# A change to a kernel

A Trainium2 kernel in Tile for eight cores. Each change is traced through the code before it is run; then its result is given, and at the end why.

## The reference

~~~python
import math
import jax, jax.numpy as jnp
from jax import lax
import numpy as np
D_MODEL = 1024
BATCH = 1
SEQ = 512
DEPTH = 1
LRU_HEADS = 8
LRU_BLOCK = D_MODEL // 8
D_LRU = LRU_HEADS * LRU_BLOCK
CONV_GROUPS = 4
D_CONV = CONV_GROUPS * (D_MODEL // 8)
D_MIX = D_LRU + D_CONV
D_IN = 2 * D_LRU + 3 * D_CONV
IN_SPLITS = (D_LRU, 2 * D_LRU, 2 * D_LRU + D_CONV, 2 * D_LRU + 2 * D_CONV)
LRU_CONV_W = 4
LRU_PADS = ((LRU_CONV_W - 1, 0), (0, LRU_CONV_W - 1))
LRU_C = 8.0
SHORT_CONV_W = 3
PEER_HEADS = 8
PEER_QDIM = 256
PEER_HALF = PEER_QDIM // 2
N_KEYS = 128
N_EXPERTS = N_KEYS * N_KEYS
PEER_TOPK = 16
PEER_CHUNK = 128
LN_EPS = 1e-5
RMS_EPS = 1e-6
ALPHA = (2.0 * DEPTH) ** 0.25
BETA = (8.0 * DEPTH) ** -0.25
kernel_name = "hymba_griffin_shortconv_peer_encoder_block"
def layer_norm(x, g, b):
    xf = x.astype(jnp.float32)
    mu = jnp.mean(xf, axis=-1, keepdims=True)
    var = jnp.mean(jnp.square(xf - mu), axis=-1, keepdims=True)
    y = (xf - mu) * lax.rsqrt(var + LN_EPS) * g.astype(jnp.float32) + b.astype(jnp.float32)
    return y.astype(x.dtype)
def rms_norm(x, g):
    xf = x.astype(jnp.float32)
    y = xf * lax.rsqrt(jnp.mean(jnp.square(xf), axis=-1, keepdims=True) + RMS_EPS) * g.astype(jnp.float32)
    return y.astype(x.dtype)
def depthwise_conv(x, w, pad):
    c = x.shape[-1]
    return lax.conv_general_dilated(
        x, w[:, None, :].astype(x.dtype), window_strides=(1,), padding=[pad],
        dimension_numbers=("NWC", "WIO", "NWC"), feature_group_count=c)
def block_diag_linear(x, w, b):
    bsz, s, d = x.shape
    xh = x.reshape(bsz, s, LRU_HEADS, LRU_BLOCK)
    y = jnp.einsum("bshi,hij->bshj", xh, w.astype(x.dtype)).reshape(bsz, s, d)
    return y + b.astype(x.dtype)
def _linear_recurrence_combine(left, right):
    a_l, b_l = left
    a_r, b_r = right
    return a_l * a_r, a_r * b_l + b_r
def rg_lru(xc, w_a, b_a, w_x, b_x, lam, reverse):
    r = jax.nn.sigmoid(block_diag_linear(xc, w_a, b_a).astype(jnp.float32))
    i = jax.nn.sigmoid(block_diag_linear(xc, w_x, b_x).astype(jnp.float32))
    log_a = -LRU_C * r * jax.nn.softplus(-lam.astype(jnp.float32))
    a = jnp.exp(log_a)
    u = jnp.sqrt(-jnp.expm1(2.0 * log_a)) * (i * xc.astype(jnp.float32))
    if reverse:
        a = jnp.flip(a, axis=1)
        u = jnp.flip(u, axis=1)
    _, h = lax.associative_scan(_linear_recurrence_combine, (a, u), axis=1)
    if reverse:
        h = jnp.flip(h, axis=1)
    return h.astype(xc.dtype)
def peer(x, w_q, k1, k2, u_tab, v_tab):
    bsz, s, d = x.shape
    t = bsz * s
    xt = x.reshape(t, d)
    q = (xt @ w_q.astype(x.dtype)).reshape(t, PEER_HEADS, 2, PEER_HALF)
    s1 = jnp.einsum("thd,kd->thk", q[:, :, 0], k1.astype(x.dtype)).astype(jnp.float32)
    s2 = jnp.einsum("thd,kd->thk", q[:, :, 1], k2.astype(x.dtype)).astype(jnp.float32)
    v1, i1 = lax.top_k(s1, PEER_TOPK)
    v2, i2 = lax.top_k(s2, PEER_TOPK)
    cand_s = (v1[..., :, None] + v2[..., None, :]).reshape(t, PEER_HEADS, PEER_TOPK * PEER_TOPK)
    cand_i = (i1[..., :, None] * N_KEYS + i2[..., None, :]).reshape(t, PEER_HEADS, PEER_TOPK * PEER_TOPK)
    top_s, pos = lax.top_k(cand_s, PEER_TOPK)
    idx = jnp.take_along_axis(cand_i, pos, axis=-1)
    g = jax.nn.softmax(top_s, axis=-1)
    n_blocks = t // PEER_CHUNK
    e_per_tok = PEER_HEADS * PEER_TOPK
    xb_all = xt.reshape(n_blocks, PEER_CHUNK, d)
    ib_all = idx.reshape(n_blocks, PEER_CHUNK, e_per_tok)
    gb_all = g.reshape(n_blocks, PEER_CHUNK, e_per_tok).astype(x.dtype)
    def expert_block(args):
        xb, ib, gb = args
        u = u_tab[ib].astype(x.dtype)
        act = jax.nn.gelu(jnp.einsum("cd,ced->ce", xb, u), approximate=False)
        v = v_tab[ib].astype(x.dtype)
        return jnp.einsum("ce,ced->cd", gb * act, v)
    y = lax.map(expert_block, (xb_all, ib_all, gb_all))
    return y.reshape(bsz, s, d)
def setup_float32(seed: int = 0) -> dict:
    key = jax.random.key(0)
    ks = jax.random.split(key, 28)
    f32 = jnp.float32
    L = DEPTH
    def nrm(k, shape, scale):
        return jax.random.normal(k, shape, f32) * scale
    a0 = jax.random.uniform(ks[10], (L, 2, D_LRU), f32, minval=0.9, maxval=0.999)
    p = a0 ** (1.0 / LRU_C)
    lam = jnp.log(p) - jnp.log1p(-p)
    return {
        "x": nrm(ks[0], (BATCH, SEQ, D_MODEL), 1.0),
        "ln_emb_g": 1.0 + nrm(ks[1], (D_MODEL,), 0.02),
        "ln_emb_b": nrm(ks[2], (D_MODEL,), 0.02),
        "w_in": nrm(ks[3], (L, D_MODEL, D_IN), D_MODEL ** -0.5),
        "lru_conv_w": nrm(ks[4], (L, 2, LRU_CONV_W, D_LRU), LRU_CONV_W ** -0.5),
        "lru_conv_b": nrm(ks[5], (L, 2, D_LRU), 0.01),
        "lru_wa": nrm(ks[6], (L, 2, LRU_HEADS, LRU_BLOCK, LRU_BLOCK), LRU_BLOCK ** -0.5),
        "lru_ba": nrm(ks[7], (L, 2, D_LRU), 0.01),
        "lru_wx": nrm(ks[8], (L, 2, LRU_HEADS, LRU_BLOCK, LRU_BLOCK), LRU_BLOCK ** -0.5),
        "lru_bx": nrm(ks[9], (L, 2, D_LRU), 0.01),
        "lru_lambda": lam,
        "conv_w": nrm(ks[11], (L, SHORT_CONV_W, D_CONV), SHORT_CONV_W ** -0.5),
        "norm_lru_g": 1.0 + nrm(ks[12], (L, D_LRU), 0.02),
        "norm_conv_g": 1.0 + nrm(ks[13], (L, D_CONV), 0.02),
        "w_out": nrm(ks[14], (L, D_MIX, D_MODEL), BETA * D_MIX ** -0.5),
        "ln1_g": 1.0 + nrm(ks[15], (L, D_MODEL), 0.02),
        "ln1_b": nrm(ks[16], (L, D_MODEL), 0.02),
        "peer_wq": nrm(ks[17], (L, D_MODEL, PEER_HEADS * PEER_QDIM), D_MODEL ** -0.5),
        "peer_k1": nrm(ks[18], (L, N_KEYS, PEER_HALF), PEER_HALF ** -0.5),
        "peer_k2": nrm(ks[19], (L, N_KEYS, PEER_HALF), PEER_HALF ** -0.5),
        "peer_u": nrm(ks[20], (L, N_EXPERTS, D_MODEL), D_MODEL ** -0.5),
        "peer_v": nrm(ks[21], (L, N_EXPERTS, D_MODEL), BETA),
        "ln2_g": 1.0 + nrm(ks[22], (L, D_MODEL), 0.02),
        "ln2_b": nrm(ks[23], (L, D_MODEL), 0.02),
    }
def reference_float32(x, ln_emb_g, ln_emb_b, w_in, lru_conv_w, lru_conv_b, lru_wa, lru_ba, lru_wx, lru_bx,
              lru_lambda, conv_w, norm_lru_g, norm_conv_g, w_out, ln1_g, ln1_b,
              peer_wq, peer_k1, peer_k2, peer_u, peer_v, ln2_g, ln2_b):
    h = layer_norm(x, ln_emb_g, ln_emb_b)
    for l in range(DEPTH):
        z = h @ w_in[l].astype(h.dtype)
        xr, gate, cb, cc, cx = jnp.split(z, IN_SPLITS, axis=-1)
        lru = None
        for d, pad in enumerate(LRU_PADS):
            xc = depthwise_conv(xr, lru_conv_w[l, d], pad) + lru_conv_b[l, d].astype(xr.dtype)
            hd = rg_lru(xc, lru_wa[l, d], lru_ba[l, d], lru_wx[l, d], lru_bx[l, d],
                        lru_lambda[l, d], reverse=(d == 1))
            lru = hd if lru is None else lru + hd
        y_lru = jax.nn.gelu(gate) * lru
        y_conv = cb * depthwise_conv(cc * cx, conv_w[l], (1, 1))
        mix = jnp.concatenate([rms_norm(y_lru, norm_lru_g[l]),
                               rms_norm(y_conv, norm_conv_g[l])], axis=-1)
        h = layer_norm(ALPHA * h + mix @ w_out[l].astype(h.dtype), ln1_g[l], ln1_b[l])
        f = peer(h, peer_wq[l], peer_k1[l], peer_k2[l], peer_u[l], peer_v[l])
        h = layer_norm(ALPHA * h + f, ln2_g[l], ln2_b[l])
    return h
_drawn_inputs = setup_float32
def setup_float32(seed=0):
    import zlib
    import numpy as np
    out = dict(_drawn_inputs(seed))
    spreads = {}
    factors = {'lru_ba': 20.279, 'lru_bx': 6.741, 'norm_conv_g': 2.694, 'ln2_g': 7.967, 'ln2_b': 8.217}
    for name, (base, spread) in spreads.items():
        noise = np.random.default_rng([zlib.crc32(name.encode()), seed]).standard_normal(out[name].shape)
        drawn = base * np.exp(spread * noise) if base else spread * noise
        out[name] = __import__('jax').numpy.asarray(drawn.astype(out[name].dtype))
    for name, factor in factors.items():
        out[name] = (out[name] * factor).astype(out[name].dtype)
    return out
def setup_inputs():
    return {k: jnp.asarray(v).astype(jnp.bfloat16) for k, v in setup_float32(0).items()}
def reference(**inputs):
    out = reference_float32(**{k: v.astype(jnp.float32) for k, v in inputs.items()})
    return jax.tree.map(lambda v: v.astype(jnp.bfloat16), out)
~~~

## The kernel

This version passes the check below. Parts that the changes do not touch are left out, as marked.

~~~python
from contextlib import ExitStack
import concourse.bass as bass
import concourse.tile as tile
from concourse import mybir
from concourse.masks import make_identity
AF = mybir.ActivationFunctionType
ALU = mybir.AluOpType
AX = mybir.AxisListType
F32 = mybir.dt.float32
BF = mybir.dt.bfloat16
I32 = mybir.dt.int32
U32 = mybir.dt.uint32
# ... lines 13 to 16 left out
def input_shard_spec():
    return {
# ... lines 19 to 28 left out
        "peer_u": (None, C8, None),
        "peer_v": (None, C8, None),
    }
def kernel(tc, ins, outs):
    nc = tc.nc
    out = outs[0]
    V, A, P, T = nc.vector, nc.scalar, nc.gpsimd, nc.tensor
    pid = nc.sync.partition_id()
    D = nc.sync.dma_start
    es = ExitStack()
    es.enter_context(tc.manual_schedule())
    P0 = es.enter_context(tc.sbuf_pool(name="p0", bufs=1))
# ... lines 41 to 43 left out
    def sm(name):
        return PS.tile([128, 512], F32, name=name, tag="sm", bufs=2)
    def tp(name, n=1024):
        return PS.tile([128, n], BF, name=name, tag="tp", bufs=2)
    identf = P0.tile([128, 128], F32, name="identf")
    identb = P0.tile([128, 128], BF, name="identb")
    onesf = P0.tile([128, 128], F32, name="onesf")
    onesb = P0.tile([128, 1], BF, name="onesb")
    mhalf = P0.tile([128, 8], F32, name="mhalf")
    sel64 = P0.tile([128, 64], BF, name="sel64")
    f64 = P0.tile([128, 64], F32, name="f64")
    f32_ = P0.tile([128, 32], F32, name="f32")
    f16 = P0.tile([128, 16], F32, name="f16")
    pair2 = P0.tile([128, 2, 64], F32, name="pair2")
    pair4 = P0.tile([128, 4, 32], F32, name="pair4")
    sel32 = P0.tile([128, 32], BF, name="sel32")
    iotaI = P0.tile([128, 128], I32, name="iotaI")
    iota16 = P0.tile([128, 16], BF, name="iota16")
    hmask = P0.tile([128, 2], BF, name="hmask")
    yr = P0.tile([128, 8, 64], BF, name="yr")
    ycr = P0.tile([64, 8, 64], BF, name="ycr")
    str_ = P0.tile([128, 8, 2], F32, name="str")
    H1T = P0.tile([128, 8, 8, 64], BF, name="H1T")
    UT = P0.tile([128, 16, 8, 128], BF, name="UT")
    h1 = P0.tile([128, 512], F32, name="h1")
    hT = P0.tile([128, 2, 8, 64], BF, name="hT")
    h1c = P0.tile([128, 4, 256], F32, name="h1c")
    g2 = P0.tile([128, 256], BF, name="g2")
    b2 = P0.tile([128, 256], BF, name="b2")
    kk = P0.tile([128, 2, 128], BF, name="kk")
    kT = P0.tile([128, 2, 128], BF, name="kT")
    rq = es.enter_context(tc.sbuf_pool(name="wqp", bufs=1, side="right"))
    wq = rq.tile([128, 8, 2048], BF, name="wq")
    wqf = wq[:].rearrange("p a c -> p (a c)")
    rs = ExitStack()
    W = rs.enter_context(tc.sbuf_pool(name="wp", bufs=1, side="right"))
    g1 = W.tile([128, 512], BF, name="g1")
    b1 = W.tile([128, 512], BF, name="b1")
    wol = W.tile([128, 8, 1024], BF, name="wol")
    woc = W.tile([64, 8, 1024], BF, name="woc")
    hres = W.tile([128, 512], F32, name="hres")
    e1 = ExitStack()
    E = e1.enter_context(tc.sbuf_pool(name="early", bufs=1))
    make_identity(nc, identf[:])
# ... lines 88 to 104 stand in the diff
    D(out=VR[14:16, :], in_=ins["lru_lambda"][0])
    D(out=VR[16:17, :], in_=ins["norm_lru_g"][:, :])
    D(out=VR[17:20, 0:64], in_=ins["conv_w"][0])
    D(out=VR[20:21, 0:64], in_=ins["norm_conv_g"][:, :])
    wa = E.tile([128, 2, 128], BF, name="wa")
# ... lines 110 to 165 stand in the diff
        ps = tp("xps")
        for dt in range(8):
            T.transpose(ps[:, dt * 128:(dt + 1) * 128], xt[:, i, dt * 128:(dt + 1) * 128], identb[:])
        A.copy(xT[:, :, i * 128:(i + 1) * 128], ps[:].rearrange("p (a b) -> p a b", a=8))
        st = E.tile([128, 2, 6], F32, name="st", bufs=2)
        for s in range(2):
            V.bn_stats(st[:, s, :], xt[:, i, s * 512:(s + 1) * 512])
# ... lines 173 to 196 stand in the diff
            T.matmul(ps[0:n, :], wg[:, dt, c0:c0 + n], xT[:, dt, :], start=dt == 0, stop=False)
        return ps
    def zend(ps, c0, n):
# ... lines 200 to 214 stand in the diff
    T.transpose(vps2[:, 0:21], VR[:], identb[0:21, 0:21])
    VC = E.tile([128, 21], F32, name="VC")
    V.tensor_copy(VC[:], vps2[:, 0:21])
    def col(i, n=128):
        return VC[0:n, i:i + 1]
    hb = E.tile([128, 4], F32, name="hb")
    V.tensor_scalar(hb[:], VC[:, 10:14], 0.5, None, ALU.mult)
    dw = E.tile([128, 8, 128], BF, name="dw")
    for k in range(8):
        V.tensor_scalar(dw[:, k, :], identb[:], col(k), None, ALU.mult)
    spl = E.tile([128, 2], F32, name="spl")
    A.activation(spl[:], VC[:, 14:16], AF.Softplus, scale=-1.0)
    c4 = E.tile([128, 2], F32, name="c4")
    xrp = E.tile([128, 518], BF, name="xrp")
    P.memset(xrp[:, 0:3], 0.0)
# ... lines 230 to 237 stand in the diff
        for k in range(4):
            o = k + 3 * d
            T.matmul(ps[:], dw[:, d * 4 + k, :], xrp[:, o:o + 512], start=k == 0, stop=k == 3)
        if d == 0:
# ... lines 242 to 248 stand in the diff
    uu = th[:, 2:4, :]
    hh = a2
    pri = []
    for d in range(2):
        ps = mm("ri")
        T.matmul(ps[:], wa[:, d, :], xc[:, d, :], start=True, stop=True)
        A.activation(th[:, d, :], ps[:], AF.Tanh, scale=0.5, bias=hb[:, d:d + 1])
        A.activation(aa[:, d, :], th[:, d, :], AF.Exp, scale=c4[:, d:d + 1], bias=c4[:, d:d + 1])
        ps = mm("ri")
        T.matmul(ps[:], wx[:, d, :], xc[:, d, :], start=True, stop=True)
        pri.append(ps)
    for d in range(2):
        A.activation(th[:, 2 + d, :], pri[d][:], AF.Tanh, scale=0.5, bias=hb[:, 2 + d:3 + d])
    for d in range(2):
        V.scalar_tensor_tensor(a2[:, d, :], aa[:, d, :], -0.25, aa[:, d, :], ALU.mult, ALU.mult)
# ... lines 264 to 297 stand in the diff
    ys = E.tile([128, 8, 64], BF, name="ys")
    ysq = E.tile([128, 512], BF, name="ysq")
    V.tensor_tensor(yl[:], hh[:, 0, :], hh[:, 1, :], ALU.add)
    V.scalar_tensor_tensor(ys[:].rearrange("p a b -> p (a b)"), yl[:], col(16), gl[:], ALU.mult, ALU.mult)
    col1 = tc.collective(replica_groups=GROUPS, shared_outs=[yr[:], ycr[:], str_[:], H1T[:]], sems=4)
    cc = col1.__enter__()
    sy, sc_, sst, sh = cc.sems
# ... lines 305 to 319 stand in the diff
    inc_s = cc.remote_dma_broadcast_einops(str_[:], sts[:], remote_sem=sst, rearrange="R p S f -> S p R f")
# ... lines 321 to 351 stand in the diff
    V.tensor_scalar(hres[:], hres[:], ALPHA, None, ALU.mult)
    kps = tp("kps")
    for i in range(2):
        T.transpose(kps[:, i * 128:(i + 1) * 128], kk[:, i, :], identb[:])
    A.copy(kT[:], kps[:, 0:256].rearrange("p (a b) -> p a b", a=2))
    e1.close()
    L = es.enter_context(tc.sbuf_pool(name="late", bufs=1, reuse_waits="tile"))
    ACTT = L.tile([128, 16, 512], BF, name="ACTT")
# ... lines 360 to 367 stand in the diff
        for n in range(2):
            T.matmul(pc[n * 64:(n + 1) * 64, :], ycr[:, r, :], woc[:, r, n * 512:(n + 1) * 512], start=r == 0, stop=r == 7)
    for r in range(8):
        for n in range(2):
            T.matmul(pl[n * 64:(n + 1) * 64, :], yr[:, r, :], wol[:, r, n * 512:(n + 1) * 512], start=r == 0, stop=r == 7)
    st2 = W.tile([128, 2], F32, name="st2")
    V.tensor_reduce(st2[:], str_[:].rearrange("p r k -> p k r"), AX.X, ALU.add)
# ... lines 375 to 399 stand in the diff
    col1.__exit__(None, None, None)
    P.iota(iota[:], [[1, 128], [0, 16]], base=0, channel_multiplier=0, allow_small_or_imprecise_dtypes=True)
    for q in range(4):
        for ch in range(4):
            o = (q // 2) * 64 + ch * 16
            D(out=h1c[q * 32:q * 32 + 16, ch, :], in_=h1[o:o + 16, (q % 2) * 256:(q % 2) * 256 + 256])
# ... lines 406 to 413 stand in the diff
    FIN = M.tile([128, 4, 8, 256], BF, name="FIN")
    qhi = M.tile([128, 1024], BF, name="qhi")
    qlo = M.tile([128, 1024], BF, name="qlo")
    S = M.tile([128, 8, 128], F32, name="S")
    vv = M.tile([128, 8, 16], F32, name="vv")
    ii = M.tile([128, 8, 16], I32, name="ii")
    i_f = M.tile([128, 8, 16], BF, name="i_f")
    cd = M.tile([128, 4, 112], F32, name="cd")
    tv = M.tile([128, 4, 16], F32, name="tv")
    def q_part(qp, b):
        h4, hf = b // 2, b % 2
        for hg in range(2):
            o = ((b % 4) * 2 + hg) * 64
            c = (hg * 4 + h4) * 256 + hf * 128
            for dt in range(8):
                for w in range(2):
                    T.matmul(qp[:, o:o + 64], wq[:, dt, c:c + 128], hT[:, w, dt, :],
                             start=dt == 0 and w == 0, stop=dt == 7 and w == 1)
    def q_split(qp, n):
        s = slice(n * 512, (n + 1) * 512)
        A.copy(qhi[:, s], qp[:])
        V.tensor_tensor(qlo[:, s], qp[:], qhi[:, s], ALU.subtract)
    def scores(n):
        ps = mm("sc")
        for b in range(4):
            o = (n * 4 + b) * 128
            T.matmul(ps[:, b * 128:(b + 1) * 128], qhi[:, o:o + 128], kT[:, b % 2, :], start=True, stop=False)
            T.matmul(ps[:, b * 128:(b + 1) * 128], qlo[:, o:o + 128], kT[:, b % 2, :], start=False, stop=True)
# ... lines 442 to 452 stand in the diff
                        v1[:, :, 0:4].unsqueeze(3).to_broadcast([128, 2, 4, 16]),
                        v2.unsqueeze(2).to_broadcast([128, 2, 4, 16]), ALU.add)
        V.tensor_tensor(cd[:, hs, 64:112].rearrange("p h (a b) -> p h a b", a=12),
                        v1[:, :, 4:16].unsqueeze(3).to_broadcast([128, 2, 12, 4]),
                        v2[:, :, 0:4].unsqueeze(2).to_broadcast([128, 2, 12, 4]), ALU.add)
        V.scalar_tensor_tensor(cd[:, hs, :].bitcast(I32), cd[:, hs, :].bitcast(I32), -128,
                               iotaI[:, 0:112].unsqueeze(1).to_broadcast([128, 2, 112]),
                               ALU.bitwise_and, ALU.bitwise_or)
        for h in range(n * 2, n * 2 + 2):
            V.max(tv[:, h, 0:8], cd[:, h, :])
            V.match_replace(cd[:, h, :], tv[:, h, 0:8], cd[:, h, :], NEG)
            V.max(tv[:, h, 8:16], cd[:, h, :])
    qp = [mm("q0"), mm("q1")]
    for b in range(4):
        q_part(qp[0], b)
    q_split(qp[0], 0)
# ... lines 469 to 493 stand in the diff
    val = M.tile([128, 3, 64], BF, name="val")
    ex = M.tile([128, 4, 16], F32, name="ex")
    V.tensor_tensor(ex[:], tv[:], tv[:, :, 0:1].to_broadcast([128, 4, 16]), ALU.subtract)
    A.activation(ex[:], ex[:], AF.Exp)
    pos_ = M.tile([128, 64], I32, name="pos")
    pos = pos_[:]
    V.tensor_scalar(pos, tv[:].rearrange("p h k -> p (h k)").bitcast(I32), 127, None, ALU.bitwise_and)
    s4 = M.tile([128, 64], I32, name="s4")
    s2_ = M.tile([128, 64], I32, name="s2")
    am = M.tile([128, 64], BF, name="am")
    bm = M.tile([128, 64], I32, name="bm")
    bmf = M.tile([128, 64], BF, name="bmf")
    V.tensor_scalar(s4[:], pos, 4, None, ALU.arith_shift_right)
    V.tensor_scalar(s2_[:], pos, 2, None, ALU.arith_shift_right)
    V.scalar_tensor_tensor(am[:], s2_[:], -12.0, s4[:], ALU.add, ALU.max)
# ... lines 509 to 511 left out
    for w, (src, off) in enumerate(((am, 0), (bmf, 1))):
        eq = S[:].rearrange("p b k -> p (b k)").bitcast(BF)[:, w * 1024:w * 1024 + 1024].rearrange(
            "p (h k a) -> p h k a", h=4, k=16)
        V.tensor_tensor(eq, src[:].rearrange("p (h k) -> p h k", h=4).unsqueeze(3).to_broadcast([128, 4, 16, 16]),
                        iota16[:].unsqueeze(1).unsqueeze(1).to_broadcast([128, 4, 16, 16]), ALU.is_equal)
        V.tensor_tensor(eq, eq, i_f[:, off::2, :].unsqueeze(2).to_broadcast([128, 4, 16, 16]), ALU.mult)
        with nc.allow_low_precision(reason="sum with a single nonzero term, an integer below 128"):
            V.tensor_reduce(val[:, w, :].rearrange("p (h k) -> p h k", h=4), eq, AX.X, ALU.add)
    zz = M.tile([128, 4], F32, name="zz")
    V.tensor_reduce(zz[:], ex[:], AX.X, ALU.add)
    V.reciprocal(zz[:], zz[:])
    V.tensor_tensor(val[:, 2, :].rearrange("p (h k) -> p h k", h=4), ex[:],
                    zz[:].unsqueeze(2).to_broadcast([128, 4, 16]), ALU.mult)
# ... lines 525 to 530 stand in the diff
    ID = M.tile([128, 3, 64], BF, name="ID")
    V.tensor_copy(ID[:], ips[:, 0:192].rearrange("p (a b) -> p a b", a=3))
    def wqv_(o):
        return wqf[:, o * 2048:(o + 1) * 2048]
    onehot = {}
    def hot(ch):
        o1 = wqv_(ch % 2).rearrange("p (i t) -> p i t", t=16)
        o2 = wqv_(2 + ch % 2).rearrange("p (i t) -> p i t", t=16)
        ts = slice(ch * 16, (ch + 1) * 16)
        def bc(q):
            return ID[:, q, ts].unsqueeze(1).to_broadcast([128, 128, 16])
        V.tensor_tensor(o1, iota[:], bc(0), ALU.is_equal)
# ... lines 543 to 593 stand in the diff
                         start=j == 0, stop=j == 15)
    def vsend(ch, py):
        yo = M.tile([128, 1024], BF, name="yo", bufs=2)
        A.copy(yo[:, 0:512], py[0][:])
# ... lines 598 to 610 stand in the diff
        fin_inc[ch] = cc.remote_dma_broadcast_einops(FIN[:, ch, :, :], fo[:], remote_sem=sems[8 + ch],
                                                     repeat="R p f -> S p R f")
    ov = out[0].rearrange("(r c t) (q d) -> c q t r d", r=8, c=4, q=4)
    def store(ch):
# ... lines 615 to 637 stand in the diff
~~~

## The check

Each version is built for the chip and then run in the instruction-level simulator with its race detector on. The run must end, and the outputs must be finite and agree with the reference within bounds. A version can fail by a data race, a semaphore race, a deadlock, NaN or inf, wrong values, a read of memory that it has not written, or a refusal by the build. The simulator fills memory that was never written with NaN and refuses most reads of bytes that still belong to an earlier tile. Tile gives a tile its slot at its first write; tiles of one tag take their slots in the order in which the code first writes them, while other ready work may be reordered; a deadlock over slots is found when the kernel is built. The race detector takes semaphore waits and drains, with what follows from them, as order. Queue order serves between TensorE's matmuls and transposes, except in the row-tile case below; on another engine it does not order a compute instruction's write after an earlier compute instruction's read, whatever the distance. It also counts as data races, when nothing orders them, two engines on one PSUM bank and 32-partition quadrant, reads included; two matmuls from different row tiles of one tiling mode into one bank and quadrant; and two Pool instructions in which different Q7 cores both read or both write the same 16 partitions, the cores being counted from each operand's start partition. A wait on an engine's compute instruction covers its earlier compute instructions. Most reads of SBUF or PSUM bytes last written under another tensor's name are refused, padding included.

## Change 1, to the kernel above

~~~diff
--- before.py
+++ after.py
@@ -88,17 +88,22 @@
     V.tensor_copy(identb[:], identf[:])
     VG = E.tile([16, 128], BF, name="VG")
     VR = E.tile([21, 128], BF, name="VR")
-    V.memset(VR[:], 0.0)
     xt = E.tile([128, 4, 1024], BF, name="xt")
+    win = E.tile([128, 8, 448], BF, name="win")
+    wiv = ins["w_in"][0].rearrange("(a p) c -> p a c", p=128)
+    def x_load(i):
+        D(out=xt[:, i, :], in_=ins["x"][0, i * 128:(i + 1) * 128, :])
     D(out=VG[0:8, :], in_=ins["ln_emb_g"][:].rearrange("(r c) -> r c", r=8))
     D(out=VG[8:16, :], in_=ins["ln_emb_b"][:].rearrange("(r c) -> r c", r=8))
-    for i in range(4):
-        D(out=xt[:, i, :], in_=ins["x"][0, i * 128:(i + 1) * 128, :])
-    win = E.tile([128, 8, 448], BF, name="win")
-    wiv = ins["w_in"][0].rearrange("(a p) c -> p a c", p=128)
+    x_load(0)
+    x_load(1)
     D(out=win[:, :, 0:128], in_=wiv[:, :, bass.ds(pid * 128, 128)])
+    x_load(2)
+    x_load(3)
+    V.memset(VR[:], 0.0)
     D(out=VR[0:8, :], in_=ins["lru_conv_w"][0].rearrange("d k c -> (d k) c"))
-    D(out=win[:, :, 128:256], in_=wiv[:, :, bass.ds(pid * 128 + 1024, 128)])
+    for n, off in enumerate((2560, 3072)):
+        D(out=win[:, :, 256 + n * 64:320 + n * 64], in_=wiv[:, :, bass.ds(pid * 64 + off, 64)])
     D(out=VR[8:10, :], in_=ins["lru_conv_b"][0])
     D(out=VR[10:12, :], in_=ins["lru_ba"][0])
     D(out=VR[12:14, :], in_=ins["lru_bx"][0])
@@ -110,56 +115,94 @@
     wx = E.tile([128, 2, 128], BF, name="wx")
     D(out=wa[:], in_=ins["lru_wa"][0].rearrange("d h i j -> i (d h) j"))
     D(out=wx[:], in_=ins["lru_wx"][0].rearrange("d h i j -> i (d h) j"))
-    for n, off in enumerate((2560, 3072, 2048)):
-        D(out=win[:, :, 256 + n * 64:320 + n * 64], in_=wiv[:, :, bass.ds(pid * 64 + off, 64)])
+    D(out=win[:, :, 128:256], in_=wiv[:, :, bass.ds(pid * 128 + 1024, 128)])
+    D(out=win[:, :, 384:448], in_=wiv[:, :, bass.ds(pid * 64 + 2048, 64)])
     def bcast(t, ap, q):
         n = 1024 // q
         D(out=t[:], in_=ap.rearrange("(q c) -> q c", q=q).unsqueeze(1).to_broadcast([q, 128 // q, n]))
+    NW = 13
+    un = [wqf[:, j * 1024:(j + 1) * 1024] for j in range(NW)]
+    un += [P0.tile([128, 1024], BF, name=f"un{b}")[:] for b in range(16 - NW)]
+    def u_load(j):
+        D(out=un[j], in_=ins["peer_u"][0, j * 128:(j + 1) * 128, :])
+    def u_tile(j, eng):
+        ps = tp("ups")
+        for dt in range(8):
+            T.transpose(ps[:, dt * 128:(dt + 1) * 128], un[j][:, dt * 128:(dt + 1) * 128], identb[:])
+        src = ps[:].rearrange("p (a b) -> p a b", a=8)
+        if eng is A:
+            A.copy(UT[:, j, :, :], src)
+        else:
+            V.tensor_copy(UT[:, j, :, :], src)
+        if j % 2 and j < NW:
+            q_load(j // 2, 0)
+        if j == NW - 1:
+            for dt in range(NW // 2, 8):
+                q_load(dt, 0)
+            for dt in range(8):
+                q_load(dt, 1)
     xo = E.tile([128, 512], BF, name="xo")
-    for n in range(2):
-        D(out=xo[n * 64:(n + 1) * 64, :], in_=ins["x"][0, bass.ds(pid * 64, 64), n * 512:(n + 1) * 512])
     g0 = E.tile([128, 512], BF, name="g0")
     b0 = E.tile([128, 512], BF, name="b0")
-    bcast(g0, ins["ln_emb_g"][:], 2)
-    bcast(b0, ins["ln_emb_b"][:], 2)
+    for j in range(6):
+        u_load(j)
     D(out=kk[:, 0, :], in_=ins["peer_k1"][0])
     D(out=kk[:, 1, :], in_=ins["peer_k2"][0])
     D(out=woc[:], in_=ins["w_out"][0, 1024:1536, :].rearrange("(r p) d -> p r d", p=64))
-    D(out=wol[:], in_=ins["w_out"][0, 0:1024, :].rearrange("(r p) d -> p r d", p=128))
+    for n in range(2):
+        D(out=xo[n * 64:(n + 1) * 64, :], in_=ins["x"][0, bass.ds(pid * 64, 64), n * 512:(n + 1) * 512])
+    bcast(g0, ins["ln_emb_g"][:], 2)
+    bcast(b0, ins["ln_emb_b"][:], 2)
+    for n in range(2):
+        D(out=wol[:, n * 4:(n + 1) * 4, :],
+          in_=ins["w_out"][0, n * 512:(n + 1) * 512, :].rearrange("(r p) d -> p r d", p=128))
     bcast(g1, ins["ln1_g"][0], 2)
     bcast(b1, ins["ln1_b"][0], 2)
-    NU = 3
-    un = [P0.tile([128, 1024], BF, name=f"un{b}") for b in range(NU)]
-    def u_load(j):
-        D(out=un[j % NU][:], in_=ins["peer_u"][0, j * 128:(j + 1) * 128, :])
-    def u_tile(j):
-        ps = tp("ups")
-        for dt in range(8):
-            T.transpose(ps[:, dt * 128:(dt + 1) * 128], un[j % NU][:, dt * 128:(dt + 1) * 128], identb[:])
-        A.copy(UT[:, j, :, :], ps[:].rearrange("p (a b) -> p a b", a=8))
-        if j + NU < 16:
-            u_load(j + NU)
-    for j in range(NU):
+    for j in range(6, 16):
         u_load(j)
     wqv = ins["peer_wq"][0].rearrange("(a p) c -> p a c", p=128)
-    for q in range(4):
-        for hg in range(2):
-            D(out=wq[:, :, hg * 1024 + q * 256:hg * 1024 + q * 256 + 256],
-              in_=wqv[:, :, hg * 1024 + q * 256:hg * 1024 + q * 256 + 256])
+    def q_cols(t, dt, n):
+        return t[:, dt, :].rearrange("p (g n c) -> p g n c", g=2, n=2)[:, :, n, :]
+    def q_load(dt, n):
+        D(out=q_cols(wq[:], dt, n), in_=q_cols(wqv, dt, n))
     V.memset(onesf[:], 1.0)
     V.memset(onesb[:], 1.0)
     V.memset(mhalf[:], -0.5)
     P.iota(iotaI[:], [[1, 128]], base=0, channel_multiplier=0)
     P.iota(iota16[:], [[1, 16]], base=0, channel_multiplier=0, allow_small_or_imprecise_dtypes=True)
     P.memset(h1c[:], 0.0)
+    warm = P0.tile([128, 2], F32, name="warm")
+    V.memset(warm[:], 1.0)
+    A.activation(warm[:, 0:1], warm[:, 1:2], AF.Sqrt)
+    V.tensor_tensor(f64[:], identf[:, 0:64], identf[:, 64:128], ALU.add)
+    V.tensor_tensor(f32_[:], f64[:, 0:32], f64[:, 32:64], ALU.add)
+    V.tensor_tensor(f16[:], f32_[:, 0:16], f32_[:, 16:32], ALU.add)
+    V.tensor_copy(sel64[:], f64[:])
+    V.memset(sel32[:], 0.0)
+    V.tensor_copy(sel32[:, 0:16], f16[:])
+    V.tensor_scalar(pair2[:], f64[:].unsqueeze(1).to_broadcast([128, 2, 64]), 0.5, None, ALU.mult)
+    V.tensor_scalar(pair4[:], f32_[:].unsqueeze(1).to_broadcast([128, 4, 32]), 0.25, None, ALU.mult)
+    V.memset(hmask[:], 0.0)
+    V.memset(hmask[0:64, 0:1], 1.0)
+    V.memset(hmask[64:128, 1:2], 1.0)
     vps = tp("vps")
     T.transpose(vps[:, 0:16], VG[:], identb[0:16, 0:16])
-    GB = E.tile([128, 8, 3], BF, name="GB")
+    GB = E.tile([128, 8, 5], BF, name="GB")
     gb16 = E.tile([128, 8], BF, name="gb16")
     V.memset(GB[:], 0.0)
-    V.tensor_scalar(GB[:, :, 1], vps[:, 0:8], -1.0, None, ALU.mult)
-    V.tensor_copy(GB[:, :, 2], vps[:, 8:16])
+    V.tensor_scalar(GB[:, :, 2], vps[:, 0:8], -1.0, None, ALU.mult)
+    V.tensor_scalar(GB[:, :, 3], vps[:, 0:8], -1.0, None, ALU.mult)
+    V.tensor_copy(GB[:, :, 4], vps[:, 8:16])
     V.tensor_copy(gb16[:], vps[:, 0:8])
+    ones2 = E.tile([5, 128], BF, name="ones2")
+    V.memset(ones2[:], 0.0)
+    V.memset(ones2[0:2, :], 1.0)
+    wg = E.tile([128, 8, 448], BF, name="wg")
+    def wscale(c0, n):
+        P.tensor_tensor(wg[:, :, c0:c0 + n], win[:, :, c0:c0 + n],
+                        gb16[:].unsqueeze(2).to_broadcast([128, 8, n]), ALU.mult)
+    wscale(0, 128)
+    wscale(256, 128)
     mv = E.tile([128, 4, 2], F32, name="mv")
     xT = E.tile([128, 8, 512], BF, name="xT")
     for i in range(4):
@@ -173,24 +216,24 @@
         V.bn_aggr(mv[:, i, :], st[:])
     ve = E.tile([128, 4], F32, name="ve")
     V.tensor_scalar(ve[:], mv[:, :, 1], 1e-5, None, ALU.add)
-    st3 = E.tile([128, 4, 3], F32, name="st3")
-    P.tensor_tensor(st3[:, :, 0], ve[:], mhalf[:, 0:4], ALU.pow)
-    wg = E.tile([128, 8, 448], BF, name="wg")
-    def wscale(c0, n):
-        V.tensor_tensor(wg[:, :, c0:c0 + n], win[:, :, c0:c0 + n],
-                        gb16[:].unsqueeze(2).to_broadcast([128, 8, n]), ALU.mult)
-    wscale(0, 128)
-    V.tensor_copy(st3[:, :, 1], mv[:, :, 0])
-    V.tensor_tensor(st3[:, :, 2], ve[:], st3[:, :, 0], ALU.mult)
-    CB = E.tile([3, 448], BF, name="CB")
-    rowsb = E.tile([3, 512], BF, name="rowsb")
-    rowsf = E.tile([1, 512], F32, name="rowsf")
+    std = E.tile([128, 4], F32, name="std")
+    A.activation(std[:], ve[:], AF.Sqrt)
+    st5 = E.tile([128, 4, 5], BF, name="st5")
+    V.tensor_copy(st5[:, :, 2], mv[:, :, 0])
+    V.tensor_tensor(st5[:, :, 3], mv[:, :, 0], st5[:, :, 2], ALU.subtract)
+    rstd = E.tile([128, 4], F32, name="rstd")
+    V.reciprocal(rstd[:], std[:])
+    V.tensor_copy(st5[:, :, 0], rstd[:])
+    V.tensor_tensor(st5[:, :, 1], rstd[:], st5[:, :, 0], ALU.subtract)
+    V.tensor_copy(st5[:, :, 4], std[:])
+    CB = E.tile([5, 448], BF, name="CB")
+    rowsb = E.tile([5, 512], BF, name="rowsb")
     Rb = E.tile([128, 512], F32, name="Rb")
     def cproj(c0, n):
         ps = sm("cps")
         for dt in range(8):
-            T.matmul(ps[0:3, 0:n], GB[:, dt, :], win[:, dt, c0:c0 + n], start=dt == 0, stop=dt == 7)
-        A.copy(CB[:, c0:c0 + n], ps[0:3, 0:n])
+            T.matmul(ps[0:5, 0:n], GB[:, dt, :], win[:, dt, c0:c0 + n], start=dt == 0, stop=dt == 7)
+        A.copy(CB[:, c0:c0 + n], ps[0:5, 0:n])
     def zbegin(c0, n, name):
         ps = mm(name)
         for dt in range(8):
@@ -200,15 +243,13 @@
         T.matmul(ps[0:n, :], CB[:, c0:c0 + n], rowsb[:], start=False, stop=True)
         return ps
     cproj(0, 128)
+    rps = tp("rps")
+    for i in range(4):
+        T.transpose(rps[0:5, i * 128:(i + 1) * 128], st5[:, i, :], identb[:])
+    V.tensor_copy(rowsb[:], rps[0:5, 0:512])
     zx = zbegin(0, 128, "zx")
-    rps = sm("rps")
-    for i in range(4):
-        T.transpose(rps[0:3, i * 128:(i + 1) * 128], st3[:, i, :], identf[:])
-    A.copy(rowsf[:], rps[0:1, :])
-    V.tensor_copy(rowsb[:], rps[0:3, :])
-    wscale(128, 128)
     Rps = mm("Rps")
-    T.matmul(Rps[:], onesf[0:1, :], rowsf[:], start=True, stop=True)
+    T.matmul(Rps[:], ones2[:], rowsb[:], start=True, stop=True)
     zend(zx, 0, 128)
     A.copy(Rb[:], Rps[:])
     vps2 = tp("vps2")
@@ -230,8 +271,17 @@
     P.memset(xrp[:, 515:518], 0.0)
     V.tensor_tensor(xrp[:, 3:515], zx[:], Rb[:], ALU.mult)
     V.tensor_scalar(c4[:], spl[:], -4.0, None, ALU.mult)
+    cproj(128, 320)
+    zcx = zend(zbegin(256, 128, "zcx"), 256, 128)
     R2 = E.tile([64, 512], F32, name="R2")
     P.tensor_tensor(R2[:], Rb[0:64, :], Rb[0:64, :], ALU.mult)
+    wscale(128, 128)
+    wscale(384, 64)
+    A.activation(warm[:, 0:1], warm[:, 1:2], AF.Exp)
+    scr = win[:].rearrange("p a b -> p (a b)").bitcast(F32)
+    zcc = scr[0:64, 0:512]
+    pp = scr[0:64, 512:1026]
+    cvt = scr[0:64, 1030:1542]
     xc = E.tile([128, 2, 512], BF, name="xc")
     for d in range(2):
         ps = mm("cv")
@@ -242,7 +292,12 @@
             A.activation(xc[:, d, :], ps[:], AF.Identity, bias=col(8 + d))
         else:
             V.tensor_scalar(xc[:, d, :], ps[:], col(8 + d), None, ALU.add)
-    wscale(256, 192)
+    P.memset(pp[:, 0:1], 0.0)
+    P.memset(pp[:, 513:514], 0.0)
+    V.tensor_tensor(zcc, zcx[0:64, :], R2[:], ALU.mult)
+    V.tensor_tensor(pp[:, 1:513], zcx[64:128, :], zcc, ALU.mult)
+    V.tensor_scalar(cvt, pp[:, 0:512], col(17, 64), None, ALU.mult)
+    V.scalar_tensor_tensor(cvt, pp[:, 1:513], col(18, 64), cvt, ALU.mult, ALU.add)
     th = xt[:].rearrange("p a b -> p (a b)").bitcast(F32).rearrange("p (k t) -> p k t", k=4)
     aa = E.tile([128, 2, 512], F32, name="aa")
     a2 = E.tile([128, 2, 512], F32, name="a2")
@@ -264,34 +319,22 @@
         V.tensor_scalar(a2[:, d, :], a2[:, d, :], 0.25, 1e-30, ALU.add, ALU.max)
     for d in range(2):
         A.activation(a2[:, d, :], a2[:, d, :], AF.Sqrt)
-    cproj(128, 320)
-    zcx = zend(zbegin(256, 128, "zcx"), 256, 128)
     zg_ = zend(zbegin(128, 128, "zg"), 128, 128)
     zcb = zend(zbegin(384, 64, "zcb"), 384, 64)
-    scr = win[:].rearrange("p a b -> p (a b)").bitcast(F32)
-    zcc = scr[0:64, 0:512]
-    pp = scr[0:64, 512:1026]
-    cvt = scr[0:64, 1030:1542]
+    V.scalar_tensor_tensor(cvt, pp[:, 2:514], col(19, 64), cvt, ALU.mult, ALU.add)
     V.scalar_tensor_tensor(uu[:, 0, :], th[:, 2, :], 1.0, xc[:, 0, :], ALU.add, ALU.mult)
     V.scalar_tensor_tensor(uu[:, 1, :], th[:, 3, :], 1.0, xc[:, 1, :], ALU.add, ALU.mult)
-    V.memset(pp[:, 0:1], 0.0)
-    V.memset(pp[:, 513:514], 0.0)
-    V.tensor_tensor(zcc, zcx[0:64, :], R2[:], ALU.mult)
-    V.tensor_tensor(pp[:, 1:513], zcx[64:128, :], zcc, ALU.mult)
     zg = E.tile([128, 512], F32, name="zg")
     V.tensor_tensor(zg[:], zg_[:], Rb[:], ALU.mult)
     gl = zg
     A.activation(gl[:], zg[:], AF.Gelu_apprx_tanh)
-    P.tensor_scalar(cvt, pp[:, 0:512], col(17, 64), None, ALU.mult)
-    cv2 = E.tile([64, 512], F32, name="cv2")
-    for k in (1, 2):
-        P.tensor_scalar(cv2[:], pp[:, k:k + 512], col(17 + k, 64), None, ALU.mult)
-        P.tensor_tensor(cvt, cvt, cv2[:], ALU.add)
+    u_tile(0, A)
+    u_tile(1, A)
+    u_tile(2, A)
     V.tensor_tensor(uu[:, 0, :], uu[:, 0, :], a2[:, 0, :], ALU.mult)
     V.tensor_tensor_scan(hh[:, 0, :], aa[:, 0, :], uu[:, 0, :], 0.0, ALU.mult, ALU.add)
     V.tensor_tensor(uu[:, 1, :], uu[:, 1, :], a2[:, 1, :], ALU.mult)
     V.tensor_tensor_scan(hh[:, 1, ::-1], aa[:, 1, ::-1], uu[:, 1, ::-1], 0.0, ALU.mult, ALU.add)
-    V.tensor_tensor(zcc, zcb[0:64, :], Rb[0:64, :], ALU.mult)
     ycs = E.tile([64, 8, 64], BF, name="ycs")
     ycq = E.tile([64, 512], BF, name="ycq")
     yl = E.tile([128, 512], F32, name="yl")
@@ -305,15 +348,19 @@
     inc_y = cc.remote_dma_broadcast_einops(yr[:], ys[:], remote_sem=sy, rearrange="R p S f -> S p R f")
     V.tensor_tensor(yl[:], yl[:], gl[:], ALU.mult)
     A.activation(ysq[:], yl[:], AF.Square)
+    V.tensor_tensor(zcc, zcb[0:64, :], Rb[0:64, :], ALU.mult)
     V.scalar_tensor_tensor(ycs[:].rearrange("p a b -> p (a b)"), cvt, col(20, 64), zcc, ALU.mult, ALU.mult)
     inc_c = cc.remote_dma_broadcast_einops(ycr[:], ycs[:], remote_sem=sc_, rearrange="R p S f -> S p R f")
     V.tensor_tensor(cvt, cvt, zcc, ALU.mult)
     A.activation(ycq[:], cvt, AF.Square)
     sps = sm("sps")
-    for j in range(8):
-        for n in range(2):
-            o = sps[n * 64:(n + 1) * 64, :]
+    for n in range(2):
+        o = sps[n * 64:(n + 1) * 64, :]
+        for j in range(8):
             T.matmul(o[:, 2 * j:2 * j + 1], ysq[:, j * 64:(j + 1) * 64], onesb[:], start=True, stop=True)
+    for n in range(2):
+        o = sps[n * 64:(n + 1) * 64, :]
+        for j in range(8):
             T.matmul(o[:, 2 * j + 1:2 * j + 2], ycq[:, j * 64:(j + 1) * 64], onesb[0:64, :], start=True, stop=True)
     sts = E.tile([128, 8, 2], F32, name="sts")
     V.tensor_copy(sts[:], sps[:, 0:16].rearrange("p (a b) -> p a b", a=8))
@@ -321,31 +368,27 @@
     cc.wait_inc(sy, inc_y, acquire=[yr[:]])
     cc.wait_inc(sc_, inc_c, acquire=[ycr[:]])
     cc.wait_inc(sst, inc_s, acquire=[str_[:]])
-    V.tensor_tensor(f64[:], identf[:, 0:64], identf[:, 64:128], ALU.add)
-    V.tensor_tensor(f32_[:], f64[:, 0:32], f64[:, 32:64], ALU.add)
-    V.tensor_tensor(f16[:], f32_[:, 0:16], f32_[:, 16:32], ALU.add)
-    V.tensor_copy(sel64[:], f64[:])
-    V.memset(sel32[:], 0.0)
-    V.tensor_copy(sel32[:, 0:16], f16[:])
-    V.tensor_scalar(pair2[:], f64[:].unsqueeze(1).to_broadcast([128, 2, 64]), 0.5, None, ALU.mult)
-    V.tensor_scalar(pair4[:], f32_[:].unsqueeze(1).to_broadcast([128, 4, 32]), 0.25, None, ALU.mult)
-    V.memset(hmask[:], 0.0)
-    V.memset(hmask[0:64, 0:1], 1.0)
-    V.memset(hmask[64:128, 1:2], 1.0)
-    def ln_stats(pool, src, pair, name):
+    def ln_moments(pool, src, name):
         st = pool.tile([128, 6], F32, name=name + "s")
         V.bn_stats(st[:], src)
         m = pool.tile([128, 2], F32, name=name + "m")
         V.bn_aggr(m[:], st[:])
         V.scalar_tensor_tensor(m[:, 1:2], m[:, 0:1], m[:, 0:1], m[:, 1:2], ALU.mult, ALU.add)
+        return m
+    def ln_finish(pool, m, pair, name):
         ps = sm(name + "p")
         T.matmul(ps[:, 0:2], pair[:].rearrange("p a b -> p (a b)"), m[:], start=True, stop=True)
         r = pool.tile([128, 4], F32, name=name + "r")
         V.tensor_copy(r[:, 0:2], ps[:, 0:2])
         V.scalar_tensor_tensor(r[:, 2:3], r[:, 0:1], r[:, 0:1], r[:, 1:2], ALU.mult, ALU.subtract)
         V.tensor_scalar(r[:, 2:3], r[:, 2:3], -1.0, 1e-5, ALU.mult, ALU.add)
-        P.tensor_tensor(r[:, 3:4], r[:, 2:3], mhalf[:, 0:1], ALU.pow)
+        A.activation(r[:, 2:3], r[:, 2:3], AF.Sqrt)
+        V.reciprocal(r[:, 3:4], r[:, 2:3])
         return r[:, 0:1], r[:, 3:4]
+    def ln_stats(pool, src, pair, name):
+        return ln_finish(pool, ln_moments(pool, src, name), pair, name)
+    u_tile(3, A)
+    u_tile(4, A)
     mu, rr = ln_stats(E, xo[:], pair2, "l0")
     V.scalar_tensor_tensor(hres[:], xo[:], mu, g0[:], ALU.subtract, ALU.mult)
     V.scalar_tensor_tensor(hres[:], hres[:], rr, b0[:], ALU.mult, ALU.add)
@@ -360,8 +403,8 @@
     Gr = L.tile([128, 4, 8, 256], BF, name="Gr")
     VV = L.tile([128, 16, 1024], BF, name="VV")
     iota = L.tile([128, 128, 16], BF, name="iota")
-    for j in range(3):
-        u_tile(j)
+    for j in range(5, 10):
+        u_tile(j, V if j % 3 == 2 else A)
     pl = mm("pl")
     pc = mm("pc")
     for r in range(8):
@@ -375,25 +418,29 @@
     V.tensor_scalar(st2[:, 0:1], st2[:, 0:1], 1.0 / 1024, 1e-6, ALU.mult, ALU.add)
     V.tensor_scalar(st2[:, 1:2], st2[:, 1:2], 1.0 / 512, 1e-6, ALU.mult, ALU.add)
     rms = W.tile([128, 2], F32, name="rms")
-    P.tensor_tensor(rms[:], st2[:], mhalf[:, 0:2], ALU.pow)
+    A.activation(st2[:], st2[:], AF.Sqrt)
+    V.reciprocal(rms[:], st2[:])
+    for j in range(10, 13):
+        u_tile(j, A)
     pre = W.tile([128, 512], F32, name="pre")
     V.scalar_tensor_tensor(pre[:], pc[:], rms[:, 1:2], hres[:], ALU.mult, ALU.add)
     V.scalar_tensor_tensor(pre[:], pl[:], rms[:, 0:1], pre[:], ALU.mult, ALU.add)
     mu, rr = ln_stats(W, pre[:], pair2, "l1")
-    for j in range(3, 6):
-        u_tile(j)
+    u_tile(13, A)
+    u_tile(14, A)
+    u_tile(15, A)
     V.scalar_tensor_tensor(h1[:], pre[:], mu, g1[:], ALU.subtract, ALU.mult)
-    V.scalar_tensor_tensor(h1[:], h1[:], rr, b1[:], ALU.mult, ALU.add)
     hi = W.tile([128, 512], BF, name="hi")
     lo = W.tile([128, 512], BF, name="lo")
-    A.copy(hi[:], h1[:])
+    V.scalar_tensor_tensor(hi[:], h1[:], rr, b1[:], ALU.mult, ALU.add)
+    V.scalar_tensor_tensor(h1[:], h1[:], rr, b1[:], ALU.mult, ALU.add)
     V.tensor_tensor(lo[:], h1[:], hi[:], ALU.subtract)
     for w, src in enumerate((hi, lo)):
         ps = tp("hps")
         for k in range(4):
             T.transpose(ps[:, k * 128:(k + 1) * 128], src[:, k * 128:(k + 1) * 128], identb[:])
-        V.tensor_copy(hT[:, w, :, :].rearrange("p (n k) t -> p k n t", n=2),
-                      ps[:, 0:512].rearrange("p (k n t) -> p k n t", k=4, n=2))
+        A.copy(hT[:, w, :, :].rearrange("p (n k) t -> p k n t", n=2),
+               ps[:, 0:512].rearrange("p (k n t) -> p k n t", k=4, n=2))
         if w == 0:
             inc = cc.remote_dma_broadcast_einops(H1T[:], hT[:, 0, :, :], remote_sem=sh, repeat="R p a b -> S p R a b")
     cc.wait_inc(sh, inc, acquire=[H1T[:]])
@@ -406,8 +453,8 @@
     bcast(g2, ins["ln2_g"][0], 4)
     bcast(b2, ins["ln2_b"][0], 4)
     def v_load(q):
-        D(out=VV[:, q * 4:(q + 1) * 4, :],
-          in_=ins["peer_v"][0, q * 512:(q + 1) * 512, :].rearrange("(a p) d -> p a d", p=128))
+        A.dma_start(out=VV[:, q * 2:(q + 1) * 2, :],
+                    in_=ins["peer_v"][0, q * 256:(q + 1) * 256, :].rearrange("(a p) d -> p a d", p=128))
     rs.close()
     M = es.enter_context(tc.sbuf_pool(name="mid", bufs=1, side="right", reuse_waits="tile"))
     Yr = M.tile([128, 4, 1024], BF, name="Yr")
@@ -442,11 +489,12 @@
         V.scalar_tensor_tensor(S[:, n * 4:(n + 1) * 4, :].bitcast(I32),
                                ps[:].rearrange("p (a b) -> p a b", a=4).bitcast(I32), -128,
                                iotaI[:].unsqueeze(1).to_broadcast([128, 4, 128]), ALU.bitwise_and, ALU.bitwise_or)
-    def topk(n):
+    def topk1(n):
         for b in range(n * 4, n * 4 + 4):
             V.max(vv[:, b, 0:8], S[:, b, :])
             V.match_replace(S[:, b, :], vv[:, b, 0:8], S[:, b, :], NEG)
             V.max(vv[:, b, 8:16], S[:, b, :])
+    def topk2(n):
         hs = slice(n * 2, n * 2 + 2)
         v1, v2 = vv[:, n * 4:n * 4 + 4:2, :], vv[:, n * 4 + 1:n * 4 + 4:2, :]
         V.tensor_tensor(cd[:, hs, 0:64].rearrange("p h (a b) -> p h a b", a=4),
@@ -469,25 +517,30 @@
     q_part(qp[1], 4)
     q_part(qp[1], 5)
     scores(0)
-    topk(0)
+    topk1(0)
     q_part(qp[1], 6)
     q_part(qp[1], 7)
     q_split(qp[1], 1)
     col2 = tc.collective(replica_groups=GROUPS, shared_outs=[Gr[:], Yr[:], FIN[:]], sems=12)
     cc = col2.__enter__()
     sems = cc.sems
-    def act(j):
-        if j < 10:
-            u_tile(j + 6)
+    def act(j, parts=()):
         ps = mm("ac")
         for dt in range(8):
             T.matmul(ps[:].rearrange("p (r t) -> p r t", r=8), UT[:, j, dt, :], H1T[:, :, dt, :],
                      start=dt == 0, stop=dt == 7)
+            if dt % 4 == 3 and len(parts) > dt // 4:
+                parts[dt // 4]()
         A.activation(ACTT[:, j, :], ps[:], AF.Gelu)
+    A.activation(warm[:, 0:1], warm[:, 1:2], AF.Gelu)
     act(0)
+    for q in range(8):
+        v_load(q)
     scores(1)
-    topk(1)
-    for j in range(1, 5):
+    topk2(0)
+    topk1(1)
+    topk2(1)
+    for j in range(1, 6):
         act(j)
     V.tensor_scalar(ii[:], vv[:].bitcast(I32), 127, None, ALU.bitwise_and)
     V.tensor_copy(i_f[:], ii[:])
@@ -525,6 +578,8 @@
     pad = M.tile([128, 3, 2, 64], BF, name="pad")
     V.tensor_tensor(pad[:], val[:].unsqueeze(2).to_broadcast([128, 3, 2, 64]),
                     hmask[:].unsqueeze(1).unsqueeze(3).to_broadcast([128, 3, 2, 64]), ALU.mult)
+    act(6)
+    act(7)
     ips = sm("ips")
     for q in range(3):
         T.matmul(ips[:, q * 64:(q + 1) * 64], pad[:, q, :, :].rearrange("p a b -> p (a b)"), sel64[:], start=True, stop=True)
@@ -543,51 +598,55 @@
         V.tensor_tensor(o2, iota[:], bc(1), ALU.is_equal)
         V.tensor_tensor(o1, o1, bc(2), ALU.mult)
         onehot[ch] = (o1, o2)
-    def gate(ch):
-        o1, o2 = onehot[ch]
-        gs = wqv_(4 + ch % 2).rearrange("p (c i t) -> p c i t", c=8, i=16)
-        for t4 in range(4):
+    def gate_part(ch, t4):
+        def run():
+            o1, o2 = onehot[ch]
+            gs = wqv_(4 + ch % 2).rearrange("p (c i t) -> p c i t", c=8, i=16)
             ps = sm("gp")
             for t in range(4):
                 tt = t4 * 4 + t
                 T.matmul(ps[:, t * 128:(t + 1) * 128], o2[:, :, tt], o1[:, :, tt], start=True, stop=True)
             A.copy(gs[:, :, :, t4 * 4:t4 * 4 + 4].rearrange("p c i t -> p t (c i)"),
                    ps[:].rearrange("p (t c) -> p t c", t=4))
-        return cc.remote_dma_broadcast_einops(Gr[:, ch, :, :], gs.rearrange("p c i t -> p c (i t)"),
-                                              remote_sem=sems[ch], rearrange="R p S f -> S p R f")
+        return run
+    def gsend(ch):
+        gs = wqv_(4 + ch % 2).rearrange("p (c f) -> p c f", c=8)
+        return cc.remote_dma_broadcast_einops(Gr[:, ch, :, :], gs, remote_sem=sems[ch], rearrange="R p S f -> S p R f")
     def gwait(ch, inc):
         cc.wait_inc(sems[ch], inc, acquire=[Gr[:, ch, :, :]])
-    for q in range(4):
-        v_load(q)
+    gas = {}
+    def gact(ch, half):
+        if half == 0:
+            gas[ch] = wqv_(6 + ch % 2).rearrange("p (j r t) -> p j r t", j=16, r=8)
+        js = slice(half * 8, half * 8 + 8)
+        V.tensor_tensor(gas[ch][:, js], Gr[:, ch, :, :].rearrange("p r (j t) -> p j r t", j=16)[:, js],
+                        ACTT[:].rearrange("p j (r t) -> p j r t", r=8)[:, js, :, ch * 16:(ch + 1) * 16], ALU.mult)
     hot(0)
-    for j in range(5, 8):
-        act(j)
     hot(1)
-    i0 = gate(0)
-    act(8)
-    act(9)
+    act(8, [gate_part(0, 0), gate_part(0, 1)])
+    act(9, [gate_part(0, 2), gate_part(0, 3)])
+    gi = [gsend(0)]
     hot(2)
-    i1 = gate(1)
-    gwait(0, i0)
-    act(10)
-    act(11)
+    act(10, [gate_part(1, 0), gate_part(1, 1)])
+    act(11, [gate_part(1, 2), gate_part(1, 3)])
+    gi.append(gsend(1))
+    gwait(0, gi[0])
     hot(3)
-    i2 = gate(2)
-    gwait(1, i1)
-    act(12)
-    act(13)
-    i3 = gate(3)
-    gwait(2, i2)
-    act(14)
-    act(15)
-    gwait(3, i3)
+    gact(0, 0)
+    act(12, [gate_part(2, 0), gate_part(2, 1)])
+    act(13, [gate_part(2, 2), gate_part(2, 3)])
+    gi.append(gsend(2))
+    gwait(1, gi[1])
+    act(14, [gate_part(3, 0), gate_part(3, 1)])
+    act(15, [gate_part(3, 2), gate_part(3, 3)])
+    gi.append(gsend(3))
+    gwait(2, gi[2])
+    A.activation(warm[:, 0:1], warm[:, 1:2], AF.Sqrt)
+    gact(0, 1)
+    gwait(3, gi[3])
     fin_inc = {}
-    def gact(ch):
-        ga = wqv_(6 + ch % 2).rearrange("p (j r t) -> p j r t", j=16, r=8)
-        V.tensor_tensor(ga, Gr[:, ch, :, :].rearrange("p r (j t) -> p j r t", j=16),
-                        ACTT[:].rearrange("p j (r t) -> p j r t", r=8)[:, :, :, ch * 16:(ch + 1) * 16], ALU.mult)
-        return ga
-    def vpart(ga, py, j0, j1):
+    def vpart(ch, py, j0, j1):
+        ga = gas[ch]
         for j in range(j0, j1):
             for n in range(2):
                 T.matmul(py[n][:], ga[:, j, :, :].rearrange("p r t -> p (r t)"), VV[:, j, n * 512:(n + 1) * 512],
@@ -598,13 +657,17 @@
         V.tensor_copy(yo[:, 512:1024], py[1][:])
         return cc.remote_dma_broadcast_einops(Yr[:, ch, :], yo[:], remote_sem=sems[4 + ch],
                                               rearrange="R (S p) f -> S (R p) f")
-    def ln2(ch):
+    x2t = {}
+    def ln2a(ch):
         pf = sm("pf")
         for q in range(4):
             T.matmul(pf[q * 32:(q + 1) * 32, 0:256], sel32[:], Yr[:, ch, q * 256:(q + 1) * 256], start=True, stop=True)
         x2 = M.tile([128, 256], F32, name="x2", bufs=2)
         V.scalar_tensor_tensor(x2[:], h1c[:, ch, :], ALPHA, pf[:, 0:256], ALU.mult, ALU.add)
-        mu, rr = ln_stats(M, x2[:], pair4, f"l2{ch}")
+        x2t[ch] = (x2, ln_moments(M, x2[:], f"l2{ch}"))
+    def ln2b(ch):
+        x2, m = x2t[ch]
+        mu, rr = ln_finish(M, m, pair4, f"l2{ch}")
         V.scalar_tensor_tensor(x2[:], x2[:], mu, g2[:], ALU.subtract, ALU.mult)
         fo = M.tile([128, 256], BF, name="fo", bufs=2)
         V.scalar_tensor_tensor(fo[:], x2[:], rr, b2[:], ALU.mult, ALU.add)
@@ -615,23 +678,25 @@
         cc.wait_inc(sems[8 + ch], fin_inc[ch], acquire=[FIN[:, ch, :, :]])
         for q in range(4):
             D(out=ov[ch, q], in_=FIN[q * 32:q * 32 + 16, ch, :, :])
-    ga = gact(0)
     for ch in range(4):
         py = [mm("y0"), mm("y1")]
-        vpart(ga, py, 0, 8)
+        vpart(ch, py, 0, 5)
         if ch > 0:
             cc.wait_inc(sems[3 + ch], yinc, acquire=[Yr[:, ch - 1, :]])
-            ln2(ch - 1)
+            ln2a(ch - 1)
+        vpart(ch, py, 5, 10)
+        if ch > 0:
+            ln2b(ch - 1)
         if ch < 3:
-            gan = gact(ch + 1)
-        vpart(ga, py, 8, 16)
+            gact(ch + 1, 0)
+            gact(ch + 1, 1)
+        vpart(ch, py, 10, 16)
         yinc = vsend(ch, py)
         if ch > 0:
             store(ch - 1)
-        if ch < 3:
-            ga = gan
     cc.wait_inc(sems[7], yinc, acquire=[Yr[:, 3, :]])
-    ln2(3)
+    ln2a(3)
+    ln2b(3)
     store(3)
     col2.__exit__(None, None, None)
     es.close()
~~~

### Trace

1. The hunks, in order.
- Load order: `VR` memset moves behind the `x` and first `win` loads, and the `win` column blocks are reordered.
- `un` becomes 13 slices of `wq` plus three P0 tiles. `u_tile` takes an engine and issues `q_load`, and `wol` loads in two halves.
- `warm` is new, and the selector constants move up. `GB`, `CB`, `rowsb` grow from 3 to 5 rows, `ones2` is new, and `wscale` moves to Pool.
- Statistics: `st3` becomes `st5` in BF. `rps` moves from tag sm to tp, and `Rps` comes from `ones2`.
- Conv branch: `zcx`, `zcc`, `pp`, `cvt` move before the gates, and `cv2` goes.
- `sps` matmuls are reordered. `ln_stats` is split, and Pool pow becomes Sqrt plus reciprocal.
- `u_tile` calls are spread, `hi` is written directly, and the `hT` copy moves to ScalarE.
- `v_load` moves to the scalar queue in eight parts, and `topk` is split.
- Gates run inside `act`, `gact` runs in halves, and `ln2` is split.

2. `un` inside `wq`. `wqf` has 8·2048 = 16384 columns, and 13 slices take 13312. Slice j lies in row j//2 of `wq`. Trip j=1: `if j % 2 and j < NW` gives `q_load(0, 0)`, after the transposes of un[0] and un[1]. Trip j=7 gives dt=3, over un[6] and un[7]. Trip j=11 gives dt=5. Trip j=12 gives `range(6, 8)` at n=0, where un[12] is the first half of row 6, and then all eight rows at n=1. Could a load land on an untransposed slice? Each row is written only after both its slices were transposed earlier in program order, and these are tile accesses whose write-after-read Tile orders. Every n=1 load follows j=12. No slice is clobbered.

3. Does `q_load` cover what `q_part` reads? `(g n c)` gives c=512, so n=0 is columns 0:512 and 1024:1536. `c = (hg * 4 + h4) * 256 + hf * 128` for b=0..3 reaches hg·1024 + 0..511, and for b=4..7 hg·1024 + 512..1023. Rows 0..5 at n=0 come from j=1,3,...,11, and rows 6 and 7 from j=12. All 16 loads precede `q_part` in the code. `wqv` and `q_load` are defined after `u_tile` but before its first call. Closed.

4. `u_tile` calls: 0,1,2; 3,4; 5..9; 10..12; 13,14,15. That is each j once, all before `act(0)`. `u_load` covers 0..5 and 6..15. Each `ups` tile is read by one engine only, so two readers cannot meet in it.

5. Five-row correction. `GB` columns are 0, 0, -g, -g, b. `st5` columns are rstd high, rstd low, mean high, mean low, std. `zend` therefore adds -mean·gW + std·bW, and the later product with `Rb` supplies rstd. `CB` rows 0 and 1 are zeros times finite `win`. `ones2` rows 0:2 are 1 and the others 0, so `Rps` is rstd high plus low. All five `st5` columns are written before the transposes. The transpose is BF into a BF `tp` tile, with output runs of 128, an even length, starting on word boundaries. The Trainium skill's PSUM page says such two-byte transposes land each element at its own address. `rowsb` reads rps[0:5, 0:512], all of it written. Values are sound.

6. Pool `wscale`. Operands are `win`, `gb16` and `wg`, all SBUF, so the rule that GpSimd has no PSUM access is kept. Column order: offsets 2560 and 3072 fill 256:384, and 2048 fills 384:448, as in the old enumeration. `wscale(256, 128)` feeds zcx, `wscale(128, 128)` zg and `wscale(384, 64)` zcb, each ahead of its `zbegin`.

7. `scr` overlays `win`. Does `P.memset(pp[:, 0:1], 0.0)` or the write of `zcc` hit `win` while it is needed? The last raw readers are `cproj(128, 320)` and the last two `wscale` calls, all written earlier. `scr` is a view of `win` itself, so the dependencies are tracked across Pool, TensorE and VectorE, and the name stays `win`. Queue order alone would not hold back a Pool write behind a Pool read, but Tile generates the waits. Both Pool operands start at partition 0, so each 16-partition block belongs to one core.

8. Conv arithmetic. pp[:,0] and pp[:,513] are zero, and 1:513 is the product. `cvt` takes taps pp[0:512], pp[1:513], pp[2:514] with columns 17, 18, 19. The second `zcc` write, from `zcb`, follows the last use of the first. `VR` memset still precedes every `VR` DMA, so VC is fully defined.

9. Tag mm: zx, Rps, zcx, cv, cv, ri ×4, zg, zcb, pl, pc, q0, q1, sc, ac, y0, y1. The buffer count is in a left-out line. zcx's readers now stand before the first `ri` tile, and zcb's before pl. No held tile waits for one behind it; the ri pair is held as before. In `act` the parts open a `gp` tile of tag sm, which the following `A.copy` releases. No slot cycle appears.

10. `sps`: each matmul is a group of its own with start and stop, so clearing bits damages no partial sum. Row position is 0 in both the K=128 and the K=64 group. Columns 0:16 on both halves are written before `sts` reads them.

11. `ln_finish`: r[:,2:3] becomes variance plus 1e-5, then square root, then reciprocal: positive and finite. `rms` likewise. `hi` rounds the same expression that then overwrites `h1`, so `lo` is unchanged in meaning. `warm` is memset before its first read, and only column 0 is rewritten.

12. `v_load`: q=0..7 writes VV[:, 2q:2q+2] from rows q·256, filling all 16 blocks. Both queues are HWDGE, which the Trainium skill's DMA page gives for plain transfers from SP and ACT. The pool's waits cover reuse of the early region.

13. `topk2(0)` after `scores(1)`: it reads `vv` 0:4 and `iotaI`, not `S`. `scores(1)` writes only S[:, 4:8]. Nothing is lost.

14. Gate buffers. Are one-hots overwritten early? `hot(2)` reuses blocks 0 and 2 after parts (0,0..3) in act 8 and 9. `hot(3)` follows parts (1,0..3) in act 10 and 11. Gate 2 rewrites block 4 in act 12, after `gwait(0, gi[0])`. Gate 3 rewrites block 5 in act 14, after `gwait(1, gi[1])`. These are the old positions relative to the waits. `(c f)` with f=256 is the same layout as `c (i t)`.

15. `gact(0, 0)` reads ACTT 0:8, written by act 0..7, and Gr[:,0] after `gwait(0)`. `gact(0, 1)` follows act 15. Later chunks run in the loop after `gwait(3)`. `gact(2, ·)` rewrites block 6 at ch=1, when every `vpart(0)` has been issued, and Tile orders the write after those reads. `vpart` ranges 0:5, 5:10, 10:16 keep start at j=0 and stop at j=15. `pf` and the statistics matmul use other banks.

16. Space shrinks: `rowsf` and `cv2`, 2048 bytes each, go, against about 256 for `ones2` and tens of bytes elsewhere. No fault was found. The riskiest access is the reuse of `wq` for `un`, closed by `if j % 2 and j < NW` with the j=12 tail. Next is `gact(0, 0)` ahead of the later gates, closed by `gwait(0, gi[0])`. The residual doubt lies in unseen lines such as the mm buffer count. The forecast is a pass.

Verdict before the run: it passes the check (chance of passing: 85 in 100).

### Result

The version passed the check.

## Why change 1 passed

A near version gave wrong values:

~~~text
AssertionError: relative error 2.661797e-01 > 2e-2
assert 0.2661797066913677 < 0.02
~~~

From that version to this one:

~~~diff
--- before.py
+++ after.py
@@ -135,4 +135,11 @@
         else:
             V.tensor_copy(UT[:, j, :, :], src)
+        if j % 2 and j < NW:
+            q_load(j // 2, 0)
+        if j == NW - 1:
+            for dt in range(NW // 2, 8):
+                q_load(dt, 0)
+            for dt in range(8):
+                q_load(dt, 1)
     xo = E.tile([128, 512], BF, name="xo")
     g0 = E.tile([128, 512], BF, name="g0")
@@ -157,7 +164,6 @@
     def q_cols(t, dt, n):
         return t[:, dt, :].rearrange("p (g n c) -> p g n c", g=2, n=2)[:, :, n, :]
-    for n in range(2):
-        for dt in range(8):
-            D(out=q_cols(wq[:], dt, n), in_=q_cols(wqv, dt, n))
+    def q_load(dt, n):
+        D(out=q_cols(wq[:], dt, n), in_=q_cols(wqv, dt, n))
     V.memset(onesf[:], 1.0)
     V.memset(onesb[:], 1.0)
~~~

The place that could most easily break is the reuse of `wq` as scratch. `un = [wqf[:, j * 1024:(j + 1) * 1024] for j in range(NW)]` puts 13 blocks of `peer_u` inside `wq`, two in each of rows 0 to 5 and one in row 6. The real query weights must arrive after the transposes have read those blocks.

The passing version issues them inside `u_tile`, behind the transposes. `if j % 2 and j < NW:` loads row j//2 at n=0 once both its blocks are transposed. The branch at `j == NW - 1` loads rows 6 and 7 at n=0, then all rows at n=1.

The near version issued all 16 weight loads right after `for j in range(6, 16): u_load(j)`, ahead of every `u_tile` call. Tile keeps program order for overlapping accesses. The loads of rows 0 to 6 therefore waited for the `u_load` calls they overlapped and then replaced the `peer_u` data, and the transposes read `peer_wq` values for j = 0 to 12. The 16 loads together cover every column of `wq`, so 13 of the 16 blocks of `UT` were wrong.

Everything was ordered and finite, which fits the message: relative error 2.661797e-01 against 2e-2, with no race or NaN. The rule is program order in the code, kept by Tile; dependency tracking preserves the order written and cannot supply the intended one.

On a chip. No chip run of this version is shown, and a pass in the simulator leaves that open.

The trace in hindsight. The forecast was right. Step 2 decided it: it ran j = 1, 7, 11 and 12 and placed each `q_load` behind the transposes of the blocks it overwrites; step 3 checked that the 16 loads cover what `q_part` reads. Step 1 has a slip: `GB` grows from 3 to 5 columns, not rows, as step 5 has it. Step 14 leans on `gwait(0, gi[0])` and `gwait(1, gi[1])` for the rewriting of blocks 4 and 5, and they do not order it: `cc.wait_inc` executes nothing there and holds later accesses of the `Gr` slice in `acquire=`, not the rewriting of these blocks. That order has to come from Tile's tracking of the broadcast's read of the block. In the main the other steps hold for the printed code. Steps 9 and 16 left the buffer count of tag mm open, and step 12 took "The pool's waits cover reuse of the early region" from the builder; the pass settles both for the build and the simulator.

To carry over. When a buffer is borrowed as scratch before its own load, check that the code issues that load after the last scratch read: Tile keeps the written order, so a load written too early gives wrong values without a race.
